# A change to a kernel

A Trainium2 kernel in Tile. Each change is traced through the code before it is run; then its result is given, and at the end why.

## The inputs

From the reference program:

~~~python
D_MODEL = 2048
BATCH = 1
SEQ = 512
DEPTH = 1
DEC_BATCH = 8
DEC_SEQ = 4
PAST_LEN = 1024
PAGE_SIZE = 128
N_BRANCH = 4
BRANCH_W = D_MODEL // N_BRANCH
CHUNK = 128
A_GROUPS = 4
A_GDIM = BRANCH_W // A_GROUPS
CONV_W = 31
H_C = 4
HD = BRANCH_W // H_C
Q_BLOCK = 128
FORGET_BIAS = 3.0
N_MEM = 256
H_M = 4
HD_M = BRANCH_W // H_M
IN_COLS = 12 * BRANCH_W + H_C + N_BRANCH * D_MODEL
ALPHA = (2 * DEPTH) ** 0.25
BETA = (8 * DEPTH) ** -0.25
LN_EPS = 1e-5
kernel_name = 'hybrid_gated_fox_gmlp_conv_step'
_first_inputs = setup_inputs
_narrow_inputs = setup_inputs
~~~

The reference program's inputs, by name, type and shape:

~~~text
x_prompt: float32 [1, 512, 2048]
x_sample: float32 [8, 4, 2048]
mem_prompt: float32 [1, 256, 2048]
cache_k: float32 [1, 80, 128, 4, 128]
cache_v: float32 [1, 80, 128, 4, 128]
cache_logf: float32 [1, 80, 128, 4]
cache_mem_k: float32 [1, 8, 256, 4, 128]
cache_mem_v: float32 [1, 8, 256, 4, 128]
state_conv: float32 [1, 8, 30, 512]
page_table: int32 [8, 8]
w_in: float32 [1, 2048, 14340]
w_mem_k: float32 [1, 2048, 512]
w_mem_v: float32 [1, 2048, 512]
ln_v_g: float32 [1, 512]
ln_v_b: float32 [1, 512]
w_s: float32 [1, 4, 128, 128]
b_s: float32 [1, 4, 128]
w_dw: float32 [1, 31, 512]
b_dw: float32 [1, 512]
ln_c_g: float32 [1, 512]
ln_c_b: float32 [1, 512]
w_pw: float32 [1, 512, 512]
b_pw: float32 [1, 512]
b_f: float32 [1, 4]
w_branch: float32 [1, 4, 512, 2048]
w_out: float32 [1, 2048, 2048]
ln_g: float32 [1, 2048]
ln_b: float32 [1, 2048]
~~~

## The kernel

This version passes the check below. Parts that the changes do not touch are left out, as marked.

~~~python
from contextlib import ExitStack
import concourse.bass as bass
import concourse.tile as tile
from concourse import mybir
from concourse._compat import with_exitstack
F32 = mybir.dt.float32
F32R = mybir.dt.float32r
I32 = mybir.dt.int32
AF = mybir.ActivationFunctionType
ALU = mybir.AluOpType
AX = mybir.AxisListType
D = 2048
BW = 512
KT = D // 128
HALF = 272
NB = 8
NPG = 8
# ... lines 18 to 21 left out
U_A, V_A, G_A, A_B, B_B, G_B, Q_C, K_C, V_C, F_C = [i * BW for i in range(10)]
G_C = F_C + 4
Q_M = G_C + BW
G_M = Q_M + BW
GATE = G_M + BW
class Side:
# ... lines 28 to 36 stand in the diff
        while self.post:
            self.post.pop(0)()
    def _run(self, c):
# ... lines 40 to 43 left out
    def step(self, n):
        n = list(n)
        for i in range(max(n)):
            for c in range(2):
                if i < n[c] and self.q[c] and self._run(c):
                    n[c] = 0
# ... lines 50 to 55 left out
class Piece:
    def __init__(self, **kw):
        self.steps = (2, 1)
        self.after = None
        self.evac = None
        self.__dict__.update(kw)
@with_exitstack
def hybrid_step(ctx: ExitStack, tc: tile.TileContext, I, O):
    nc = tc.nc
    V, S, G, T, SP = nc.vector, nc.scalar, nc.gpsimd, nc.tensor, nc.sync
# ... lines 66 to 78 stand in the diff
        return big.tile(shape, dt, tag="s2", bufs=4, name=nm(n))
    def st(shape, dt=F32, n="st"):
        return big.tile(shape, dt, tag="st", bufs=8, name=nm(n))
    def ps():
        return ps_p.tile([128, 512], F32, tag="ps", name=nm("ps"))
    def accb():
        return acc_p.tile([128, 512], F32, tag="acc", name=nm("acc"))
    def ct(shape, dt=F32, n="c"):
        return const.tile(shape, dt, name=nm(n))
    w_in = I["w_in"][0]
# ... lines 89 to 92 left out
    memp = I["mem_prompt"][0]
    ck = I["cache_k"][0].rearrange("n p h d -> (n p) (h d)")
    cv = I["cache_v"][0].rearrange("n p h d -> (n p) (h d)")
    clf = I["cache_logf"][0].rearrange("n p h -> n (p h)")
    cmk = I["cache_mem_k"][0]
    cmv = I["cache_mem_v"][0]
    side = Side()
    ident = ct([128, 128], n="ident")
    caus = ct([128, 128], n="caus")
    blku = ct([32, 32], n="blku")
# ... lines 103 to 108 stand in the diff
    idx = big.tile([128, 64], I32, tag="ph", bufs=1, name="idx")
    stats = ct([128, 40], n="stats")
    bf8 = ct([8, 1], n="bf8")
    eps = ct([128, 1], n="eps")
    lf = ct([128, 5, 4], n="lf")
    cq = ct([128, 4, 4], n="cq")
    def tri(out, n, sign, op, fill):
        G.affine_select(out=out, in_=out, pattern=[[sign, n]], base=0, channel_multiplier=-sign,
                        compare_op=op, fill=fill)
    def consts_first():
        G.memset(ident, 0.0)
        G.affine_select(out=ident, in_=ident, pattern=[[-1, 128]], base=0, channel_multiplier=1,
                        compare_op=ALU.not_equal, fill=1.0)
    def consts_rest():
        pf = st([128, 1], n="pf")
        G.iota(pf, pattern=[[0, 1]], base=0, channel_multiplier=1, allow_small_or_imprecise_dtypes=True)
        G.dma_start(out=idx, in_=I["page_table"].rearrange("b g -> (b g)").partition_broadcast(128))
        G.memset(eps, EPS)
        V.memset(bf8, 0.0)
        G.dma_start(out=bf8[0:4], in_=I["b_f"].rearrange("o h -> h o"))
# ... lines 129 to 132 left out
        G.affine_select(out=blku, in_=blku, pattern=[[-4, 8], [0, 4]], base=0, channel_multiplier=1,
                        compare_op=ALU.is_ge, fill=0.0)
        V.tensor_copy(out=expd.rearrange("p (h y) -> p h y", h=4), in_=blku.unsqueeze(1).to_broadcast([32, 4, 32]))
        V.tensor_reduce(out=mhead, in_=ident.rearrange("p (h y) -> p h y", h=4), axis=AX.X, op=ALU.add)
        V.memset(ncr.bitcast(F32), 0.0)
        V.tensor_scalar(out=idx, in0=idx, scalar1=128.0, scalar2=pf, op0=ALU.mult, op1=ALU.add)
# ... lines 139 to 142 left out
        for _ in range(6):
# ... lines 144 to 146 left out
        V.tensor_scalar(out=mnew, in0=b[:, 0:32], scalar1=-1.0, scalar2=-NEG, op0=ALU.add, op1=ALU.mult)
        yield
    def t_cconv():
        w = s2([124, 128], n="wdwr")
        G.dma_start(out=w, in_=I["w_dw"][0].rearrange("j (c p) -> (j c) p", p=128))
        c = s2([16, 128], n="cstr")
        for i, k in enumerate(("b_dw", "ln_c_g", "ln_c_b", "b_pw")):
            G.dma_start(out=c[4 * i:4 * i + 4], in_=I[k].rearrange("o (c p) -> (o c) p", p=128))
        for _ in range(4):
            yield
# ... lines 157 to 163 stand in the diff
        B["cst"] = t[:, 124:140]
        yield
    xhl = [None] * 4
    xraw, xsraw = [None] * 4, [None] * 4
    def x_load(kg):
        a = slot([128, 4, 512], n="xr")
        xraw[kg] = a
# ... lines 171 to 182 stand in the diff
    def split(hi, lo, src):
        S.activation(out=hi, in_=src, func=AF.Copy)
        V.tensor_tensor(out=lo, in0=src, in1=hi.bitcast(F32), op=ALU.subtract)
    def split_later(hi, lo, src, e=V):
        S.activation(out=hi, in_=src, func=AF.Copy)
        side.later(lambda: e.tensor_tensor(out=lo, in0=src, in1=hi.bitcast(F32), op=ALU.subtract))
    def x_make(kg, k):
        a, b = xraw[kg], xsraw[kg]
        if k == 0:
            xhl[kg] = (slot([128, 4, 2, HALF], F32R, n="xh"), slot([128, 4, 2, HALF], F32R, n="xl"))
        h, l = xhl[kg]
        for hf in range(2):
            p = ps()
            for j in range(2):
                T.transpose(p[:, j * 128:(j + 1) * 128], a[:, 2 * hf + j, k * 128:(k + 1) * 128], ident)
            T.transpose(p[:, 256:272], b[:, hf, k * 128:(k + 1) * 128], ident[0:16, 0:16])
# ... lines 199 to 208 stand in the diff
            p.st[c] = [accb() for _ in p.parts]
# ... lines 210 to 225 stand in the diff
            p.later = evac_col(p, 0)
    def evac_col(p, c):
        return [p.fn(c, i, p.st[c][i][:, 0:hi - lo]) for i, (lo, hi) in enumerate(p.parts)]
    def std_evac(p):
        for f in p.later + evac_col(p, 1):
            if f:
# ... lines 232 to 243 stand in the diff
                    if done:
                        done()
                p.evac = ev
            pieces.append(p)
# ... lines 248 to 250 left out
    def add_proj(col, fn, done=None, **kw):
        for m in range(2):
            add_pair(w_in[:, col + m * 256:col + (m + 1) * 256], xmov,
                     lambda c, hf, a, m=m: fn(2 * m + c, hf, a), done if m == 1 else None, **kw)
    def tcols(j):
        return j // 2, (j % 2) * 128
    B = {}
    def blk(n):
        B[n] = slot([128, 4, 2, HALF], n=n)
        return B[n]
    def lazy(n):
        return B[n] if n in B else blk(n)
    tasks = {}
    def ev_qc(c, hf, a):
        S.activation(out=lazy("qc")[:, c, hf, :], in_=a, func=AF.Copy, scale=QS)
    def ev_kc(c, hf, a):
        V.tensor_copy(out=lazy("kc")[:, c, hf, :], in_=a)
    def ev_vc(c, hf, a):
        S.activation(out=lazy("vcT")[:, c, hf, :], in_=a, func=AF.Copy)
    def tok_major(src, j, bank):
        n = 32 if j == 4 else 128
        if j == 4:
            sm = s2([128, 4, 32], n="sm")
            G.tensor_copy(out=sm.rearrange("p c (x y) -> p c x y", x=2), in_=src[:, :, :, 256:272])
        for c in range(4):
            if j == 4:
                i = sm[:, c, :]
            else:
                hf, o = tcols(j)
                i = src[:, c, hf, o:o + 128]
            T.transpose(bank[0:n, c * 128:(c + 1) * 128], i, ident)
# ... lines 282 to 290 left out
    def t_vtok():
        B["vt"] = slot([128, 4, 512], n="vt")
        for j in range(5):
            n = 32 if j == 4 else 128
            b = ps()
            tok_major(B["vcT"], j, b)
            d = vsC if j == 4 else B["vt"][:, j, :]
            V.tensor_copy(out=d, in_=b[0:n])
# ... lines 299 to 308 stand in the diff
        for kt in range(KT):
            for mp in range(2):
                for hf in range(2):
                    T.matmul(out=p.acc[hf][0:8, 0:HALF], lhsT=p.w[:, kt, :],
# ... lines 313 to 322 left out
        V.tensor_copy(out=zs, in_=zf[:, :, 256:272])
# ... lines 324 to 336 left out
        V.tensor_scalar(out=a, in0=z, scalar1=-1.0, scalar2=None, op0=ALU.mult)
        V.tensor_tensor(out=a, in0=a, in1=z, op=ALU.max)
        S.activation(out=e, in_=a, func=AF.Exp, scale=-1.0)
        V.tensor_scalar(out=u, in0=e, scalar1=1.0, scalar2=None, op0=ALU.add)
        S.activation(out=l, in_=u, func=AF.Ln)
        yield
        V.tensor_scalar(out=m, in0=u, scalar1=1.0, scalar2=None, op0=ALU.is_equal)
        V.tensor_scalar(out=a, in0=u, scalar1=-1.0, scalar2=None, op0=ALU.add)
        V.tensor_tensor(out=a, in0=a, in1=m, op=ALU.add)
        V.reciprocal(out=a, in_=a)
        V.tensor_tensor(out=l, in0=l, in1=a, op=ALU.mult)
        V.tensor_tensor(out=l, in0=l, in1=m, op=ALU.add)
        V.tensor_tensor(out=l, in0=l, in1=e, op=ALU.mult)
        V.tensor_scalar(out=z, in0=z, scalar1=0.0, scalar2=None, op0=ALU.min)
        V.tensor_tensor(out=lf, in0=z, in1=l, op=ALU.subtract)
        SP.dma_start(out=O["lfp"].rearrange("(j p) h -> p j h", p=128), in_=lf[:, 0:4, :])
        SP.dma_start(out=O["lfs"], in_=lf[0:32, 4, :])
# ... lines 354 to 359 left out
        lv = lf[:, 0:4, :].rearrange("p j h -> p (j h)")
        T.matmul(out=b[:, 0:16], lhsT=tt[:, 0:128], rhs=lv, start=True, stop=True)
        T.matmul(out=b[:, 16:32], lhsT=tt[:, 128:256], rhs=lv, start=True, stop=True)
        tot = st([128, 4, 4], n="tot")
        V.tensor_copy(out=cq.rearrange("p j h -> p (j h)"), in_=b[:, 0:16])
        V.tensor_copy(out=tot.rearrange("p j h -> p (j h)"), in_=b[:, 16:32])
# ... lines 366 to 374 left out
        V.tensor_scalar(out=nt, in0=b[0:4], scalar1=-1.0, scalar2=None, op0=ALU.mult)
# ... lines 376 to 385 left out
        V.tensor_reduce(out=nmx[:, 0:groups], in_=P, axis=AX.X, op=ALU.max, negate=True)
# ... lines 387 to 393 left out
    def t_attn_c():
        q, k, vt = B["qc"], B["kc"], B["vt"]
        jobs = [(h, qt) for h in range(4) for qt in range(4)]
        Ps, PTs = {}, {}
# ... lines 398 to 416 left out
        def st_t(h, qt):
# ... lines 418 to 422 left out
            PT = s2([128, 512], n="PT")
            S.activation(out=PT[:, 0:n], in_=b[:, 0:n], func=AF.Copy)
            PTs[h, qt] = PT
        def st_v(h, qt):
            hf, o = tcols(qt)
            PT = PTs.pop((h, qt))
# ... lines 429 to 434 left out
        for i in range(n + 2):
# ... lines 436 to 440 left out
            if 0 <= i - 1 < n:
                st_t(*jobs[i - 1])
                yield
# ... lines 444 to 572 stand in the diff
                T.transpose(b[:, pg * 128:(pg + 1) * 128], L[:, o:o + 128], ident)
            for pg in range(pc):
                d = PT[:, kc * pc + pg, :, 0:16].rearrange("p b (h t) -> p b h t", h=4)
                i = b[:, pg * 128:(pg + 1) * 128].rearrange("p (h b t) -> p b h t", h=4, b=8)
                if pg % 2:
                    V.tensor_copy(out=d, in_=i)
                else:
                    S.activation(out=d, in_=i, func=AF.Copy)
# ... lines 581 to 587 stand in the diff
        def final(g, Oa):
            b = ps()
# ... lines 590 to 597 left out
        for i, (g, pg) in enumerate(vo):
            if pg == 0:
                ob = ps()
            vr = vl.pop(i)
# ... lines 602 to 682 stand in the diff
            mem["k"] = [s2([128, 512], n="mk") for _ in range(2)]
            for j in range(2):
                S.activation(out=mem["k"][j], in_=mem["a", 0, j], func=AF.Copy)
                SP.dma_start(out=O["mkp"][j * 128:(j + 1) * 128], in_=mem["k"][j])
# ... lines 687 to 698 left out
    def t_attn_m():
        q, mkv = B["qm"], B["mkv"]
        jobs = [(h, hf) for h in range(4) for hf in range(2)]
        Ps, PTs = {}, {}
# ... lines 703 to 740 left out
    def ev_gate(n, br, wait=()):
        tmp = {}
        def fn(c, hf, a):
            if br not in B:
                side.finish(*[tasks[t] for t in wait])
                B[br] = (slot([128, 4, 2, HALF], F32R, n="bh"), slot([128, 4, 2, HALF], F32R, n="bl"))
            if c % 2 == 0 and hf == 0:
                tmp[0] = kt_t([128, 2, 2, HALF], n="sg")
            sg = tmp[0][:, c % 2, hf, :]
            S.activation(out=sg, in_=a, func=AF.Sigmoid)
            V.tensor_tensor(out=sg, in0=a, in1=sg, op=ALU.mult)
            def rest():
                V.tensor_tensor(out=sg, in0=sg, in1=B[n][:, c, hf, :], op=ALU.mult)
                split(B[br][0][:, c, hf, :], B[br][1][:, c, hf, :], sg)
            return rest
        return fn
    hacc = [None] * 4
    def add_gates(i, br, first, afters=None):
        for m in range(8):
            sgs = {}
            def ev_sig(c, hf, a, sgs=sgs):
                if not sgs:
                    sgs[0] = kt_t([128, 2, 2, HALF], n="gs")
                S.activation(out=sgs[0][:, c, hf, :], in_=a, func=AF.Sigmoid)
            def ev_prod(c, hf, a, sgs=sgs, m=m):
                mt = 2 * m + c
                if hacc[mt // 4] is None:
                    hacc[mt // 4] = slot([128, 4, 2, HALF], n="h")
                hd = hacc[mt // 4][:, mt % 4, hf, :]
                s = sgs[0][:, c, hf, :]
                if first:
                    V.tensor_tensor(out=hd, in0=a, in1=s, op=ALU.mult)
                else:
                    V.tensor_tensor(out=s, in0=a, in1=s, op=ALU.mult)
                    G.tensor_tensor(out=hd, in0=hd, in1=s, op=ALU.add)
            col = GATE + i * D + m * 256
            add_pair(w_in[:, col:col + 256], xmov, ev_sig, after=afters if m == 7 else None)
            add_pair(w_branch[i, :, m * 256:(m + 1) * 256], [lambda: flat(B[br])], ev_prod)
    def ev_va(c, hf, a):
        S.activation(out=lazy("va")[:, c, hf, :], in_=a, func=AF.Gelu_apprx_tanh)
    def ev_ua(c, hf, a):
        S.activation(out=lazy("ua")[:, c, hf, :], in_=a, func=AF.Gelu_apprx_tanh)
    def t_a():
# ... lines 784 to 786 left out
        lng, lnb = cA[:, 1024:1536], cA[:, 1536:2048]
        wsS = cA[0:32, 2048:2176].rearrange("p (g b t) -> p g b t", g=4, b=8)
# ... lines 789 to 800 stand in the diff
        for j in range(5):
            n = 32 if j == 4 else 128
            b = ps()
            tok_major(B["va"], j, b)
            V.bn_stats(out=stt[0:n, j], in_=b[0:n])
# ... lines 806 to 811 stand in the diff
        yield
        for j in (4, 0, 1, 2, 3):
            n = 32 if j == 4 else 128
            d = vs if j == 4 else vt[:, j]
# ... lines 816 to 825 left out
        V.tensor_copy(out=wsT, in_=b)
        yield
        rep = s2([128, 32], n="rep")
        V.tensor_copy(out=rep.rearrange("p (b t) -> p b t", b=8), in_=ident[:, 0:4].unsqueeze(1).to_broadcast([128, 8, 4]))
        b = ps()
        T.matmul(out=b[0:32, 0:512], lhsT=rep, rhs=wsT, start=True, stop=True)
        w4 = s2([32, 4, 4], n="w4")
        V.tensor_copy(out=w4, in_=b[0:32, 0:512].rearrange("p (g t) -> p g t", g=4)[:, :, 0:4])
# ... lines 834 to 855 left out
        V.tensor_tensor(out=t, in0=b[:, 0:128].rearrange("p (g b t) -> p g b t", g=4, b=8),
                        in1=bsb[:, :, 0:4].unsqueeze(2).to_broadcast([128, 4, 8, 4]), op=ALU.add)
        uv = u[:, :, :, 256:272]
        V.tensor_tensor(out=uv, in0=t.rearrange("p g (x b) t -> p g x (b t)", x=2), in1=uv, op=ALU.mult)
        yield
    def ev_ab(c, hf, a):
        S.activation(out=lazy("ab")[:, c, hf, :], in_=a, func=AF.Copy)
# ... lines 863 to 868 left out
        S.activation(out=sg, in_=a, func=AF.Sigmoid)
        ab = B["ab"][:, c, hf, :]
        V.tensor_tensor(out=B["hb"][:, c, 30 + hf * 256:30 + (hf + 1) * 256], in0=ab[:, 0:256], in1=sg[:, 0:256],
                        op=ALU.mult)
        V.tensor_tensor(out=B["hs"][:, c, 4 * hf:4 * hf + 4, 30:34],
                        in0=ab[:, 256:272].rearrange("p (b t) -> p b t", b=4),
                        in1=sg[:, 256:272].rearrange("p (b t) -> p b t", b=4), op=ALU.mult)
    def t_b():
        hb, hs = B["hb"], B["hs"]
        wdw, cst = B["wdw"], B["cst"]
# ... lines 879 to 897 left out
        S.activation(out=o, in_=b[0:30], func=AF.Copy)
        SP.dma_start(out=O["cvp"], in_=o)
# ... lines 900 to 975 left out
        S.activation(out=sg, in_=a, func=AF.Sigmoid)
        V.tensor_tensor(out=lazy("gb")[:, c, hf, :], in0=a, in1=sg, op=ALU.mult)
# ... lines 978 to 981 left out
        V.scalar_tensor_tensor(out=o, in0=a, scalar=B["cst"][:, 12 + c:13 + c], in1=B["gb"][:, c, hf, :], op0=ALU.add,
                               op1=ALU.mult)
# ... lines 984 to 994 left out
    def fin_x(g, j):
        def go():
            t = fin["x", g, j] = slot([128, D], n="xa")
            if j == 2:
                SP.dma_start(out=t[0:32], in_=xs)
            else:
                SP.dma_start(out=t, in_=xp[(2 * g + j) * 128:(2 * g + j + 1) * 128])
            if "st" not in fin:
                fin["st"] = slot([128, 3, 8, 6], n="fst")
        return go
    def fin_p(k):
        def go():
            fin[k] = slot([128, D], n=k)
            SP.dma_start(out=fin[k], in_=I[k][0].partition_broadcast(128))
        return go
# ... lines 1010 to 1032 left out
    def t_ln(g):
# ... lines 1034 to 1051 left out
        for j in js:
            n, mv, r = par[j]
            x = fin["x", g, j]
            for q in range(4):
# ... lines 1056 to 1067 left out
                else:
                    SP.dma_start(out=d, in_=xq)
                for _ in range(4 - g):
                    yield 1
# ... lines 1072 to 1111 stand in the diff
        add_pair(I["w_pw"][0][:, m * 256:(m + 1) * 256], [lambda: flat(B["yhl"])],
                 lambda c, hf, a, m=m: ev_pw(2 * m + c, hf, a))
    add_gates(1, "brB", False, [h_split(0), h_split(1), h_split(2), None])
    marks["out"] = len(pieces)
# ... lines 1116 to 1133 stand in the diff
        for i, p in enumerate(pieces):
            p.i = i
        nload, nconv = 0, 0
        def load():
            nonlocal nload
            pieces[nload].load(pieces[nload])
            nload += 1
        def conv():
# ... lines 1142 to 1169 stand in the diff
                mm_k(pieces[i], pieces[i].mov(), c, k)
            side.flush()
            if j == 11:
# ... lines 1173 to 1187 stand in the diff
                p.after()
        pieces[-1].evac()
        side.finish(*side.q[0])
        side.finish(*[g for q in side.q for g in list(q)])
# ... lines 1192 to 1198 left out
def kernel(**inputs):
# ... lines 1200 to 1210 left out
    for i, shape in enumerate(_OUTS):
        outs.append(nc.dram_tensor(f"out_{i}_dram", shape, _mybir.dt.float32, kind="ExternalOutput").ap())
# ... lines 1213 to 1231 left out
~~~

## The check

Each version is built for the chip and then run in the instruction-level simulator with its race detector on. The run must end, and the outputs must be finite and agree with the reference within bounds. A version can fail by a data race, a semaphore race, a deadlock, NaN or inf, wrong values, a read of memory that it has not written, or a refusal by the build. The simulator fills memory that was never written with NaN and refuses most reads of bytes that still belong to an earlier tile. Tile gives a tile its slot at its first write; tiles of one tag take their slots in the order in which the code first writes them, while other ready work may be reordered; a deadlock over slots is found when the kernel is built.

## Change 1, to the kernel above

~~~diff
--- before.py
+++ after.py
@@ -28,9 +28,14 @@
     def __init__(self):
         self.q = ([], [])
         self.post = []
+        self.vec = None
     def add(self, gen, chain):
         self.q[chain].append(gen)
         return gen
+    def vector(self, n):
+        for _ in range(n):
+            if self.vec and next(self.vec, self) is self:
+                self.vec = None
     def later(self, f):
         self.post.append(f)
     def flush(self):
@@ -66,13 +71,14 @@
     const = ctx.enter_context(tc.tile_pool(name="const", bufs=1))
     big = ctx.enter_context(tc.tile_pool(name="big", bufs=1))
     acc_p = ctx.enter_context(tc.tile_pool(name="acc", bufs=4, space=bass.MemoryType.PSUM))
+    dram = ctx.enter_context(tc.tile_pool(name="dram", bufs=1, space=bass.MemoryType.DRAM))
     ps_p = ctx.enter_context(tc.tile_pool(name="ps", bufs=4, space=bass.MemoryType.PSUM))
     cnt = [0]
     def nm(p):
         cnt[0] += 1
         return f"{p}{cnt[0]}"
     def slot(shape, dt=F32, n="slot"):
-        return big.tile(shape, dt, tag="slot", bufs=17, name=nm(n))
+        return big.tile(shape, dt, tag="slot", bufs=18, name=nm(n))
     def kt_t(shape, dt=F32, n="kt"):
         return big.tile(shape, dt, tag="kt", bufs=3, name=nm(n))
     def s2(shape, dt=F32, n="s2"):
@@ -103,6 +109,7 @@
     expd = ct([32, 128], n="expd")
     mnew = ct([128, 32], n="mnew")
     mhead = ct([128, 4], n="mhead")
+    cqr = ct([128, 1], n="cqr")
     vsC = ct([64, 512], n="vsC")[32:64]
     ncr = ct([128, 256], F32R, n="ncr")
     nsel = ct([128, 2, 4], F32R, n="nsel")
@@ -157,7 +164,7 @@
         b = ps()
         T.transpose(b[:, 0:124], w, ident[0:124, 0:124])
         T.transpose(b[:, 128:144], c, ident[0:16, 0:16])
-        t = big.tile([128, 140], F32, tag="ph", bufs=1, name="wdwc")
+        t = big.tile([128, 140], F32, tag="wdw", bufs=1, name="wdwc")
         V.tensor_copy(out=t[:, 0:124], in_=b[:, 0:124])
         V.tensor_copy(out=t[:, 124:140], in_=b[:, 128:144])
         B["wdw"] = t[:, 0:124].rearrange("p (j c) -> p j c", j=31)
@@ -171,12 +178,12 @@
         if kg:
             SP.dma_start(out=a, in_=xp[:, kg * 512:(kg + 1) * 512].rearrange("(j p) c -> p j c", p=128))
             return
-        p = pieces[0]
-        p.raw = big.tile([128, 4, 256], F32, tag="raw", bufs=3, name=nm("raw"))
+        for p in pieces[0:2]:
+            p.raw = big.tile([128, 2, 256], F32, tag="raw", bufs=5, name=nm("raw"))
         for k in range(4):
             SP.dma_start(out=a[:, :, k * 128:(k + 1) * 128],
                          in_=xp[:, k * 128:(k + 1) * 128].rearrange("(j p) c -> p j c", p=128))
-            SP.dma_start(out=p.raw[:, k], in_=p.src[k * 128:(k + 1) * 128])
+            SP.dma_start(out=pieces[k // 2].raw[:, k % 2], in_=w_in[k * 128:(k + 1) * 128, Q_C:Q_C + 256])
     def xs_load(kg):
         xsraw[kg] = kt_t([16, 2, 512], n="xsr")
         SP.dma_start(out=xsraw[kg], in_=xs[:, kg * 512:(kg + 1) * 512].rearrange("(j p) c -> p j c", p=16))
@@ -199,10 +206,10 @@
             split(h[:, k, hf, :], l[:, k, hf, :], p[:, 0:HALF])
     pieces = []
     def std_load(p):
-        p.raw = big.tile([128, 4, 256], F32, tag="raw", bufs=3, name=nm("raw"))
+        p.raw = big.tile([128, 2, 256], F32, tag="raw", bufs=5, name=nm("raw"))
         SP.dma_start(out=p.raw, in_=p.src.rearrange("(k p) c -> p k c", p=128))
     def std_conv(p):
-        p.w = big.tile([128, 2, 4, 256], F32R, tag="whl", bufs=3, name=nm("whl"))
+        p.w = big.tile([128, 2, 2, 256], F32R, tag="whl", bufs=4, name=nm("whl"))
         split_later(p.w[:, 0], p.w[:, 1], p.raw, G if marks["dw"] <= p.i < marks["pw"] else V)
     def mm_k(p, mv, c, k):
         if p.first and k == 0:
@@ -210,16 +217,17 @@
         for wp, mp in ((0, 0), (0, 1), (1, 0)):
             for i, (lo, hi) in enumerate(p.parts):
                 T.matmul(out=p.st[c][i][:, 0:hi - lo], lhsT=p.w[:, wp, k, c * 128:(c + 1) * 128],
-                         rhs=mv[mp][:, k, lo:hi], start=p.first and k == 0 and wp == 0 and mp == 0,
-                         stop=p.last and k == 3 and wp == 1)
+                         rhs=mv[mp][:, p.k0 + k, lo:hi], start=p.first and k == 0 and wp == 0 and mp == 0,
+                         stop=p.last and k == 1 and wp == 1)
     def std_mm(p):
         mv = p.mov()
+        n = p.steps
+        if marks["dw"] <= p.i < marks["pw"] and pieces[p.i - 1].last:
+            n = (n[0], 0)
+        side.step(n)
+        side.vector(rate(p.i))
         for c in range(2):
-            n = p.steps
-            if c == 0 and marks["dw"] <= p.i < marks["pw"] and pieces[p.i - 1].last:
-                n = (n[0], 0)
-            side.step(n)
-            for k in range(4):
+            for k in range(2):
                 mm_k(p, mv, c, k)
             side.flush()
         if p.last:
@@ -232,12 +240,12 @@
                 f()
     def add_pair(src, movs, fn, done=None, parts=((0, HALF), (HALF, 2 * HALF)), steps=(2, 1), after=None):
         s = {}
-        n = len(movs)
+        n = 2 * len(movs)
         for g in range(n):
-            p = Piece(src=src[g * 512:(g + 1) * 512], mov=movs[g], first=g == 0, last=g == n - 1, st=s, fn=fn,
-                      load=std_load, conv=std_conv, mm=std_mm, parts=parts, steps=steps)
-            if after:
-                p.after = after[g]
+            p = Piece(src=src[g * 256:(g + 1) * 256], mov=movs[g // 2], k0=2 * (g % 2), first=g == 0, last=g == n - 1,
+                      st=s, fn=fn, load=std_load, conv=std_conv, mm=std_mm, parts=parts, steps=steps)
+            if after and g % 2:
+                p.after = after[g // 2]
             if p.last:
                 def ev(p=p):
                     std_evac(p)
@@ -299,10 +307,10 @@
             SP.dma_start(out=O["vs"] if j == 4 else O["vp"][j * 128:(j + 1) * 128], in_=d)
             yield
     def f_load(p):
-        p.raw = big.tile([128, 16, 4], F32, tag="raw", bufs=3, name=nm("raw"))
+        p.raw = big.tile([128, 16, 4], F32, tag="raw", bufs=5, name=nm("raw"))
         SP.dma_start(out=p.raw, in_=w_in[:, F_C:F_C + 4].rearrange("(k p) c -> p k c", p=128))
     def f_conv(p):
-        p.w = big.tile([128, 16, 8], F32R, tag="whl", bufs=3, name=nm("whl"))
+        p.w = big.tile([128, 16, 8], F32R, tag="whl", bufs=4, name=nm("whl"))
         split(p.w[:, :, 0:4], p.w[:, :, 4:8], p.raw)
     def f_mm(p):
         p.acc = [accb(), accb()]
@@ -444,129 +452,161 @@
             if i < n:
                 st_s(*jobs[i])
                 yield
-    PGS = ((7, 6, 5, 4, 3, 2, 1, 0), (7, 6, 5, 4))
-    def t_decode(q, npg, load_k, load_v, fox):
+    qscr = {k: dram.tile([32, 512], F32, name="q" + k) for k in ("qc", "qm")}
+    S_ = {}
+    def t_qtok(k):
+        b = ps()
+        tok_major(B[k], 4, b)
+        yield
+        t = s2([32, 512], n="qt")
+        V.tensor_copy(out=t, in_=b[0:32])
+        SP.dma_start(out=qscr[k], in_=t)
+        if k == "qc":
+            side.vec = v_scores()
+        yield
+    def v_scores():
+        batches = [("qc", b, NPG) for b in range(3)] + [("qm", b, 2) for b in range(8)] + \
+                  [("qc", b, NPG) for b in range(3, 8)]
+        S_["qc"] = kt_t([128, 1056], n="L")
+        kr = kt_t([128, 2, 512], n="kr")
+        qb = slot([128, 4, 512], n="qb")
+        pages = [(k, b, pg, i) for i, (k, b, n) in enumerate(batches) for pg in range(n)]
+        done = {"qc": 0, "qm": 0}
+        def load_page(n):
+            if n < len(pages):
+                k, b, pg, _ = pages[n]
+                if k == "qc":
+                    gpage(kr[:, n % 2], ck, b, pg)
+                else:
+                    SP.dma_start(out=kr[:, n % 2], in_=cmk[b, pg * 128:(pg + 1) * 128].rearrange("p h d -> p (h d)"))
+        def load_q(i, t):
+            if i < len(batches):
+                k, b, _ = batches[i]
+                r = b * 4 + t
+                SP.dma_start(out=qb[:, t], in_=qscr[k][r:r + 1].rearrange("o c -> (o c)").partition_broadcast(128))
+        load_page(0)
+        for t in range(4):
+            load_q(0, t)
+        for _ in range(24):
+            yield
+        for n, (k, b, pg, i) in enumerate(pages):
+            if k == "qm" and k not in S_:
+                S_[k] = s2([128, 256], n="Lm")
+            for t in range(4):
+                for h in range(4):
+                    o = pg * 128 + h * 32 + b * 4 + t
+                    junk = S_["junk"] if "junk" in S_ else S_.setdefault("junk", ct([128, 128], n="junk"))
+                    V.tensor_tensor_reduce(out=junk, in0=kr[:, n % 2, h * 128:(h + 1) * 128],
+                                           in1=qb[:, t, h * 128:(h + 1) * 128], op0=ALU.mult, op1=ALU.add, scale=1.0,
+                                           scalar=0.0, accum_out=S_[k][:, o:o + 1])
+                    yield
+                if t == 0:
+                    load_page(n + 1)
+                if t == 0 and pg == 0 and i:
+                    load_q(i, 3)
+                if t and pg == batches[i][2] - 1:
+                    load_q(i + 1, t - 1)
+            if pg == batches[i][2] - 1:
+                done[k] += 1
+                if done[k] == 8:
+                    tasks["d" + k] = side.add(t_decode(k), 0)
+    def t_new():
+        while any(tasks["f"] in c for c in side.q):
+            yield
+        L = S_["qc"]
+        prep = kt_t([128, 1088], n="prep")
+        b = ps()
+        T.matmul(out=b[:, 0:4], lhsT=expd, rhs=lf[0:32, 4, :], start=True, stop=True)
+        t4 = st([128, 4], n="t4")
+        V.tensor_tensor(out=t4, in0=b[:, 0:4], in1=mhead, op=ALU.mult)
+        V.tensor_reduce(out=cqr, in_=t4, axis=AX.X, op=ALU.add)
+        nl = prep[0:32, 0:128]
+        V.tensor_scalar(out=nl.rearrange("p (h y) -> p h y", h=4),
+                        in0=lf[0:32, 4, :].unsqueeze(2).to_broadcast([32, 4, 32]), scalar1=-1.0, scalar2=None,
+                        op0=ALU.mult)
+        qn = prep[:, 128:256].rearrange("p (h y) -> p h y", h=4)
+        kn = prep[:, 256:384].rearrange("p (h y) -> p h y", h=4)
+        for d, sr in ((qn, B["qc"]), (kn, B["kc"])):
+            V.tensor_copy(out=d.rearrange("p h (x y) -> p h x y", x=2), in_=sr[:, :, :, 256:272])
+        yield
+        b = ps()
+        T.matmul(out=b[:, 0:32], lhsT=nl, rhs=blku, start=True, stop=False)
+        for h in range(4):
+            T.matmul(out=b[32 * h:32 * h + 32, 0:32], lhsT=qn[:, h], rhs=kn[:, h], start=False, stop=True)
+        V.scalar_tensor_tensor(out=L[:, NPG * 128:NPG * 128 + 32], in0=b[:, 0:32], scalar=cqr, in1=mnew, op0=ALU.add,
+                               op1=ALU.add)
+        yield
+    def t_bias():
+        L = S_["qc"]
+        idxl = st([64, 1], I32, n="idxl")
+        G.dma_start(out=idxl, in_=I["page_table"].rearrange("b (g o) -> (b g) o", o=1))
+        gl = s2([64, 512], n="gl")
+        G.indirect_dma_start(out=gl, out_offset=None, in_=clf,
+                             in_offset=bass.IndirectOffsetOnAxis(ap=idxl[:, 0:1], axis=0))
+        prep = kt_t([128, 1088], n="prep")
+        ts = prep[:, 0:256]
+        G.memset(ts, 1.0)
+        tri(ts[:, 0:128], 128, -1, ALU.is_gt, 0.0)
+        for _ in range(3):
+            yield 1
+        b = ps()
+        for h in range(4):
+            T.transpose(b[:, h * 64:(h + 1) * 64], gl.rearrange("p (s h) -> p h s", h=4)[:, h, :], ident[0:64, 0:64])
+        lp, ls = prep[:, 256:512], prep[:, 512:768]
+        V.tensor_copy(out=lp, in_=b[:, 0:256])
+        lpv, lsv = [t.rearrange("p (y g) -> p g y", g=NPG) for t in (lp, ls)]
+        V.memset(lsv[:, NPG - 1], 0.0)
+        for g in range(NPG - 2, -1, -1):
+            V.tensor_tensor(out=lsv[:, g], in0=lsv[:, g + 1], in1=lpv[:, g + 1], op=ALU.add)
+        yield 1
+        b = ps()
+        T.matmul(out=b[:, 0:256], lhsT=ts[:, 0:128], rhs=lp, start=True, stop=False)
+        T.matmul(out=b[:, 0:256], lhsT=ts[:, 128:256], rhs=ls, start=False, stop=True)
+        lv = L[:, 0:NPG * 128].rearrange("p (g y t) -> p g y t", g=NPG, t=4)
+        V.tensor_tensor(out=lv, in0=lv,
+                        in1=b[:, 0:256].rearrange("p (y g) -> p g y", g=NPG).unsqueeze(3).to_broadcast([128, NPG, 32, 4]),
+                        op=ALU.add)
+        yield 1
+    def t_decode(k):
+        q, L = B[k], S_[k]
+        fox = k == "qc"
+        npg = NPG if fox else 2
+        nv = 2 if fox else 1
         pc = min(npg, 4)
-        nch = npg // pc
-        nk = pc * 128
-        hp = 4 // pc
-        tot = npg * 128 + (32 if fox else 0)
-        L = kt_t([128, tot], n="L")
-        Qz = kt_t([128, 1056], n="Qz")
-        G.memset(Qz, 0.0)
-        for g in range(2):
-            V.tensor_copy(out=Qz[:, g * 528:(g + 1) * 528].rearrange("p (b y) -> p b y", y=132)[:, :, 0:128]
-                          .rearrange("p b (h y) -> p b h y", h=4)[:, :, :, 0:4],
-                          in_=q[:, :, g, 256:272].rearrange("p h (b t) -> p b h t", b=4))
-        order = [(kc, b) for kc in range(nch) for b in range(8)]
-        loaded = {0: load_k(*order[0])}
-        bank = [None]
-        pend = []
-        def qk(kt, kc, b):
-            if b == 0:
-                bank[0] = ps()
-            for h in range(4):
-                T.matmul(out=bank[0][32 * h:32 * h + 32, 0:nk], lhsT=Qz[:, b * 128 + h * 32:b * 128 + h * 32 + 32],
-                         rhs=kt[:, h, :], start=b == 0, stop=b == 7)
-            if b == 7:
-                V.tensor_copy(out=L[:, kc * nk:(kc + 1) * nk], in_=bank[0][:, 0:nk])
-        for i, (kc, b) in enumerate(order):
-            if i + 1 < len(order):
-                loaded[i + 1] = load_k(*order[i + 1])
-            kr = loaded.pop(i)
-            kt = (slot if pc == 4 else kt_t)([128, 4, nk], n="KT")
-            for h0 in range(0, 4, hp):
-                tb = ps()
-                for x in range(hp):
-                    for pg in range(pc):
-                        o = x * nk + pg * 128
-                        T.transpose(tb[:, o:o + 128], kr[:, pg, (h0 + x) * 128:(h0 + x + 1) * 128], ident)
-                kv = kt[:, h0:h0 + hp, :].rearrange("p h k -> p (h k)")
-                if (h0 // hp) % 2:
-                    V.tensor_copy(out=kv, in_=tb)
-                else:
-                    S.activation(out=kv, in_=tb, func=AF.Copy)
-                if pend and h0 == hp:
-                    qk(*pend.pop())
-                yield
-            pend.append((kt, kc, b))
-        yield 1
-        qk(*pend.pop())
-        yield 1
         if fox:
-            while "f" not in tasks or any(tasks["f"] in c for c in side.q):
-                yield 1
-            cqr = st([128, 1], n="cqr")
-            t4 = st([128, 4], n="t4")
-            b = ps()
-            T.matmul(out=b[:, 0:4], lhsT=expd, rhs=lf[0:32, 4, :], start=True, stop=True)
-            V.tensor_tensor(out=t4, in0=b[:, 0:4], in1=mhead, op=ALU.mult)
-            V.tensor_reduce(out=cqr, in_=t4, axis=AX.X, op=ALU.add)
-            yield
-            prep = slot([128, 2176], n="prep")
-            nl = prep[0:32, 0:128]
-            V.tensor_scalar(out=nl.rearrange("p (h y) -> p h y", h=4),
-                            in0=lf[0:32, 4, :].unsqueeze(2).to_broadcast([32, 4, 32]), scalar1=-1.0, scalar2=None,
-                            op0=ALU.mult)
-            qn = prep[:, 128:256].rearrange("p (h y) -> p h y", h=4)
-            kn = prep[:, 256:384].rearrange("p (h y) -> p h y", h=4)
-            for d, sr in ((qn, q), (kn, B["kc"])):
-                V.tensor_copy(out=d.rearrange("p h (x y) -> p h x y", x=2), in_=sr[:, :, :, 256:272])
-            yield 1
-            b = ps()
-            T.matmul(out=b[:, 0:32], lhsT=nl, rhs=blku, start=True, stop=False)
-            for h in range(4):
-                T.matmul(out=b[32 * h:32 * h + 32, 0:32], lhsT=qn[:, h], rhs=kn[:, h], start=False, stop=True)
-            V.scalar_tensor_tensor(out=L[:, npg * 128:tot], in0=b[:, 0:32], scalar=cqr, in1=mnew, op0=ALU.add,
-                                   op1=ALU.add)
-            yield
-            idxl = st([64, 1], I32, n="idxl")
-            G.dma_start(out=idxl, in_=I["page_table"].rearrange("b (g o) -> (b g) o", o=1))
-            gl = prep[0:64, 384:896]
-            G.indirect_dma_start(out=gl, out_offset=None, in_=clf,
-                                 in_offset=bass.IndirectOffsetOnAxis(ap=idxl[:, 0:1], axis=0))
-            tm = kt_t([128, 1024], F32R, n="tm")
-            ts_ = prep[:, 896:1024]
-            G.memset(ts_, 1.0)
-            tri(ts_, 128, -1, ALU.is_gt, 0.0)
-            G.memset(tm[:, 0:896].bitcast(F32), 1.0)
-            V.tensor_copy(out=tm[:, 896:1024], in_=ts_)
-            yield 1
-            b = ps()
-            for h in range(4):
-                T.transpose(b[:, h * 64:(h + 1) * 64], gl.rearrange("p (s h) -> p h s", h=4)[:, h, :], ident[0:64, 0:64])
-            lp = prep[:, 1024:1280].rearrange("p (h b g) -> p h b g", h=4, b=8)
-            S.activation(out=lp.rearrange("p h b g -> p (h b g)"), in_=b[:, 0:256], func=AF.Copy)
-            lr = slot([128, 2, 8, 128], F32R, n="lr")
-            for pg in range(8):
-                src = lp[:, :, :, pg].unsqueeze(3).to_broadcast([128, 4, 8, 4])
-                split_later(lr[:, 0, pg].rearrange("p (h b t) -> p h b t", b=8, h=4),
-                            lr[:, 1, pg].rearrange("p (h b t) -> p h b t", b=8, h=4), src)
-                if pg % 2:
-                    yield 1
-            yield 1
-            for kc in range(nch):
-                b = ps()
-                for pg in PGS[kc]:
-                    i = pg - 4 * kc
-                    w = 512 if i > 3 else (i + 1) * 128
-                    r = tm[:, 0:512] if i > 3 else tm[:, 512 + (3 - i) * 128:1024]
-                    for hl in range(2):
-                        T.matmul(out=b[:, 0:w], lhsT=lr[:, hl, pg], rhs=r, start=pg == PGS[kc][0] and hl == 0,
-                                 stop=pg == PGS[kc][-1] and hl == 1)
-                lv = L[:, kc * nk:(kc + 1) * nk]
-                V.scalar_tensor_tensor(out=lv, in0=b[:, 0:nk], scalar=cqr, in1=lv, op0=ALU.add, op1=ALU.add)
-                yield
+            yield from t_bias()
+        for kc in range(npg // pc):
+            b = ps()
+            for pg in range(pc):
+                o = (kc * pc + pg) * 128
+                T.transpose(b[:, pg * 128:(pg + 1) * 128], L[:, o:o + 128], ident)
+            d = L[:, kc * pc * 128:(kc + 1) * pc * 128]
+            if fox:
+                V.tensor_scalar(out=d, in0=b[:, 0:pc * 128], scalar1=cqr, scalar2=None, op0=ALU.add)
+            else:
+                V.tensor_copy(out=d, in_=b[:, 0:pc * 128])
             yield 1
         scale = softmax(L.rearrange("p (g n) -> p g n", g=1))
         yield 1
         scale()
         yield 1
-        PT = slot([128, npg, 8, 32], n="PTs")
+        vo = [(g, pg) for g in range(2) for pg in range(npg)]
+        vl = {}
+        def load_v(i):
+            if i < len(vo):
+                g, pg = vo[i]
+                vl[i] = slot([128, 4, 512], n="vr")
+                if fox:
+                    for j in range(4):
+                        gpage(vl[i][:, j], cv, 4 * g + j, pg)
+                else:
+                    SP.dma_start(out=vl[i], in_=cmv[4 * g:4 * g + 4, pg * 128:(pg + 1) * 128]
+                                 .rearrange("b p h d -> p b (h d)"))
+        for i in range(nv):
+            load_v(i)
+        PT = (slot if fox else s2)([128, npg, 8, 32], n="PTs")
         G.memset(PT[:, :, :, 16:32], 0.0)
-        vo = [(g, pg) for g in range(2) for pg in range(npg)]
-        vl = {i: load_v(*vo[i]) for i in range(2)}
-        for kc in range(nch):
+        for kc in range(npg // pc):
             b = ps()
             for pg in range(pc):
                 o = (kc * pc + pg) * 128
@@ -581,7 +621,7 @@
             yield 1
         if fox:
             b = ps()
-            T.transpose(b[0:32, 0:128], L[:, npg * 128:tot], ident)
+            T.transpose(b[0:32, 0:128], L[:, npg * 128:npg * 128 + 32], ident)
             PnT = s2([64, 128], n="PnT")[32:64]
             V.tensor_copy(out=PnT, in_=b[0:32, 0:128])
         yield 1
@@ -602,81 +642,58 @@
             for j in range(4):
                 T.matmul(out=ob[32 * j:32 * j + 32, :], lhsT=PT[:, pg, 4 * g + j, :], rhs=vr[:, j, :], start=pg == 0,
                          stop=pg == npg - 1)
-            if i + 2 < len(vo):
-                vl[i + 2] = load_v(*vo[i + 2])
+            load_v(i + nv)
             if ready and pg == 1:
                 final(*ready)
             if pg == npg - 1:
                 Oa = s2([128, 512], n="Oall")
                 V.tensor_copy(out=Oa, in_=ob)
                 ready = (g, Oa)
-            yield 1
-            yield 1
+            for _ in range(4 - nv):
+                yield 1
         final(*ready)
         yield
     def gpage(dst, src, b, pg):
         j = b * NPG + pg
         G.indirect_dma_start(out=dst, out_offset=None, in_=src,
                              in_offset=bass.IndirectOffsetOnAxis(ap=idx[:, j:j + 1], axis=0))
-    def gather_k(kc, b):
-        t = slot([128, 4, 512], n="kr")
-        for pg in range(4):
-            gpage(t[:, pg], ck, b, kc * 4 + pg)
-        return t
-    def gather_v(g, pg):
-        t = slot([128, 4, 512], n="vr")
-        for j in range(4):
-            gpage(t[:, j], cv, 4 * g + j, pg)
-        return t
-    def mload_k(kc, b):
-        t = slot([128, 2, 512], n="mkr")
-        SP.dma_start(out=t, in_=cmk[b].rearrange("(g p) h d -> p g (h d)", p=128))
-        return t
-    def mload_v(g, pg):
-        t = slot([128, 4, 512], n="mvr")
-        SP.dma_start(out=t, in_=cmv[4 * g:4 * g + 4, pg * 128:(pg + 1) * 128].rearrange("b p h d -> p b (h d)"))
-        return t
     def ev_qm(c, hf, a):
         S.activation(out=lazy("qm")[:, c, hf, :], in_=a, func=AF.Copy, scale=QS)
     mem = {}
     def m_load(p):
-        p.raw = big.tile([128, 2, 512], F32, tag="raw", bufs=3, name=nm("raw"))
-        SP.dma_start(out=p.raw, in_=p.src.rearrange("(k p) c -> p k c", p=128))
-        if p.wi == 0:
-            if p.kp == 0:
+        p.raw = big.tile([128, 512], F32, tag="raw", bufs=5, name=nm("raw"))
+        SP.dma_start(out=p.raw, in_=p.src)
+        if p.wi == 0 and p.kt % 2 == 0:
+            if p.kt == 0:
                 mem["ring"] = slot([128, 4, 2, 256], n="mr")
-            t = mem["ring"][:, p.kp % 4]
-            SP.dma_start(out=t, in_=memp[:, p.kp * 256:(p.kp + 1) * 256].rearrange("(j p) c -> p j c", p=128))
-            mem["r", p.kp] = t
+            t = mem["ring"][:, p.kt // 2 % 4]
+            SP.dma_start(out=t, in_=memp[:, p.kt * 128:(p.kt + 2) * 128].rearrange("(j p) c -> p j c", p=128))
+            mem["r"] = t
     def m_conv(p):
-        p.w = big.tile([128, 2, 2, 512], F32R, tag="whl", bufs=3, name=nm("whl"))
+        p.w = big.tile([128, 2, 512], F32R, tag="whl", bufs=4, name=nm("whl"))
         split_later(p.w[:, 0], p.w[:, 1], p.raw)
-        if p.wi == 0:
-            t = mem.pop(("r", p.kp))
+        if p.wi == 0 and p.kt % 2 == 0:
+            t = mem["ring"][:, p.kt // 2 % 4]
             b = ps()
             for k in range(2):
                 for j in range(2):
                     T.transpose(b[:, (2 * k + j) * 128:(2 * k + j + 1) * 128], t[:, j, k * 128:(k + 1) * 128], ident)
-            if p.kp == 0:
+            if p.kt == 0:
                 mem["T"] = slot([128, 2, 2, 512], F32R, n="mT")
-            m = mem["T"][:, p.kp % 2]
+            m = mem["T"][:, p.kt // 2 % 2]
             split_later(m[:, 0], m[:, 1], b)
-            mem["t", p.kp] = m
     def m_mm(p):
-        side.step(p.steps)
-        m = mem["t", p.kp]
-        if p.kp == 0:
+        side.step(p.steps if p.wi == 0 else (0, 0))
+        side.vector(rate(p.i) if p.wi == 0 else 0)
+        m = mem["T"][:, p.kt // 2 % 2]
+        if p.kt == 0:
             for j in range(2):
                 mem["a", p.wi, j] = accb()
-        for k in range(2):
-            for j in range(2):
-                for mp, wp in ((0, 0), (0, 1), (1, 0)):
-                    T.matmul(out=mem["a", p.wi, j], lhsT=m[:, mp, (2 * k + j) * 128:(2 * k + j + 1) * 128],
-                             rhs=p.w[:, wp, k, :], start=p.kp == 0 and k == 0 and mp == 0 and wp == 0,
-                             stop=p.kp == 7 and k == 1 and mp == 1)
+        for j in range(2):
+            for mp, wp in ((0, 0), (0, 1), (1, 0)):
+                T.matmul(out=mem["a", p.wi, j], lhsT=m[:, mp, (2 * (p.kt % 2) + j) * 128:(2 * (p.kt % 2) + j + 1) * 128],
+                         rhs=p.w[:, wp], start=p.kt == 0 and mp == 0 and wp == 0, stop=p.kt == 15 and mp == 1)
         side.flush()
-        if p.wi == 1:
-            mem.pop(("t", p.kp))
     def m_evac(p):
         if p.wi == 0:
             B["mkv"] = slot([128, 2048], n="mkv")
@@ -789,12 +806,8 @@
         SP.dma_start(out=cA[:, 512:1024], in_=I["b_s"].rearrange("o g t -> (o g t)").partition_broadcast(128))
         SP.dma_start(out=lng, in_=I["ln_v_g"][0].partition_broadcast(128))
         SP.dma_start(out=lnb, in_=I["ln_v_b"][0].partition_broadcast(128))
-        wr = s2([128, 4, 128], n="wsr")
-        SP.dma_start(out=wr, in_=I["w_s"][0].rearrange("g t s -> t g s"))
-        G.affine_select(out=wr, in_=wr, pattern=[[0, 4], [-1, 128]], base=0, channel_multiplier=1,
-                        compare_op=ALU.is_ge, fill=0.0)
         vt = slot([128, 4, 512], n="vta")
-        vs = s2([32, 512], n="vsa")
+        vs = kt_t([32, 512], n="vsa")
         stt = stats[:, 0:30].rearrange("p (j s) -> p j s", j=5)
         mv = stats[:, 30:40].rearrange("p (j s) -> p j s", j=5)
         V.memset(mv, 1.0)
@@ -806,6 +819,10 @@
             S.activation(out=vs if j == 4 else vt[:, j], in_=b[0:n], func=AF.Copy)
             V.bn_aggr(out=mv[0:n, j], in_=stt[0:n, j])
             yield
+        wr = s2([128, 4, 128], n="wsr")
+        SP.dma_start(out=wr, in_=I["w_s"][0].rearrange("g t s -> t g s"))
+        G.affine_select(out=wr, in_=wr, pattern=[[0, 4], [-1, 128]], base=0, channel_multiplier=1,
+                        compare_op=ALU.is_ge, fill=0.0)
         rstd = st([128, 5], n="rstd")
         S.activation(out=rstd, in_=mv[:, :, 1], func=AF.Sqrt, bias=eps)
         V.reciprocal(out=rstd, in_=rstd)
@@ -1072,40 +1089,42 @@
         for d, xq in behind:
             S.dma_start(out=d, in_=xq)
     def qc_done():
-        tasks["dk"] = side.add(t_decode(B["qc"], NPG, gather_k, gather_v, True), 0)
+        side.add(t_qtok("qc"), 1)
     def kc_done():
         tasks["ko"] = side.add(t_kout(), 1)
+        side.add(t_new(), 1)
     def vc_done():
         tasks["vt"] = side.add(t_vtok(), 1)
         tasks["ac"] = side.add(t_attn_c(), 1)
     def qm_done():
-        tasks["dm"] = side.add(t_decode(B["qm"], 2, mload_k, mload_v, False), 0)
+        side.add(t_qtok("qm"), 0)
     add_proj(Q_C, ev_qc, qc_done)
-    fp = Piece(load=f_load, conv=f_conv, mm=f_mm)
+    fp = Piece(load=f_load, conv=f_conv, mm=f_mm, last=True)
     fp.evac = lambda: f_evac(fp)
     pieces.append(fp)
     add_proj(K_C, ev_kc, kc_done)
     add_proj(V_C, ev_vc, vc_done)
-    add_proj(Q_M, ev_qm)
-    for kp in range(8):
+    add_proj(Q_M, ev_qm, qm_done)
+    for kt in range(KT):
         for wi, w in enumerate(("w_mem_k", "w_mem_v")):
-            p = Piece(load=m_load, conv=m_conv, mm=m_mm, wi=wi, kp=kp, src=I[w][0][kp * 256:(kp + 1) * 256])
-            if kp == 7:
+            p = Piece(load=m_load, conv=m_conv, mm=m_mm, wi=wi, kt=kt, last=kt == KT - 1, src=I[w][0][kt * 128:(kt + 1) * 128])
+            if kt == KT - 1:
                 p.evac = lambda p=p: m_evac(p)
             pieces.append(p)
-    marks = {"qm": len(pieces) - 16}
-    add_proj(V_A, ev_va, lambda: tasks.__setitem__("a", side.add(t_a(), 1)))
+    marks = {}
+    add_proj(V_A, ev_va, lambda: tasks.__setitem__("a", side.add(t_a(), 0)))
     add_proj(U_A, ev_ua, lambda: B.__setitem__("ua_done", 1))
-    add_proj(G_C, ev_gate("qc", "brC", ("dk", "ac")))
-    add_gates(2, "brC", True)
-    add_proj(G_M, ev_gate("qm", "brM", ("dm", "am")))
+    add_proj(G_A, ev_gate("ua", "brA", ("a",)))
+    marks["gates"] = len(pieces)
+    add_gates(0, "brA", True)
+    add_proj(G_M, ev_gate("qm", "brM", ("am", "dqm")))
     add_gates(3, "brM", False)
     marks["conv"] = len(pieces)
     add_proj(A_B, ev_ab)
     add_proj(B_B, ev_bb, lambda: tasks.__setitem__("b", side.add(t_b(), 1)))
-    marks["dw"] = len(pieces) + 4
-    add_proj(G_A, ev_gate("ua", "brA", ("a",)))
-    add_gates(0, "brA", False)
+    marks["dw"] = len(pieces) + 8
+    add_proj(G_C, ev_gate("qc", "brC", ("ac", "dqc")))
+    add_gates(2, "brC", False)
     add_proj(G_B, ev_gb)
     marks["pw"] = len(pieces)
     for m in range(2):
@@ -1116,18 +1135,19 @@
     for g in range(2):
         for m in range(8):
             add_pair(w_out[:, m * 256:(m + 1) * 256], hmov, ev_out(g), done_out(g, m), parts=OPARTS[g:g + 1], steps=(1, 1))
+    def rate(i):
+        return 5
     at = {
-        marks["qm"]: qm_done,
         marks["conv"]: lambda: side.add(t_cconv(), 1),
         marks["pw"]: lambda: side.finish(tasks["b"]),
         marks["out"]: h_split(3),
-        marks["out"] + 1: fin_x(0, 0),
-        marks["out"] + 2: fin_x(0, 1),
-        marks["out"] + 3: fin_x(0, 2),
-        marks["out"] + 8: fin_p("ln_g"),
-        marks["out"] + 12: fin_p("ln_b"),
-        marks["out"] + 22: fin_x(1, 0),
-        marks["out"] + 26: fin_x(1, 1),
+        marks["out"] + 2: fin_x(0, 0),
+        marks["out"] + 4: fin_x(0, 1),
+        marks["out"] + 6: fin_x(0, 2),
+        marks["out"] + 16: fin_p("ln_g"),
+        marks["out"] + 24: fin_p("ln_b"),
+        marks["out"] + 44: fin_x(1, 0),
+        marks["out"] + 52: fin_x(1, 1),
     }
     with tc.manual_schedule():
         n = len(pieces)
@@ -1142,28 +1162,31 @@
             nonlocal nconv
             pieces[nconv].conv(pieces[nconv])
             nconv += 1
-            while nload < min(nconv + 2, n):
+            while nload < min(nconv + 4, n):
                 load()
         consts_first()
         xs_load(0)
         x_load(0)
-        nload = 1
+        nload = 2
         for kg in (1, 2):
             xs_load(kg)
             x_load(kg)
             load()
-        seq = [(i, k) for i in range(4) for k in range(4)]
-        p = pieces[0]
-        p.w = big.tile([128, 2, 4, 256], F32R, tag="whl", bufs=3, name=nm("whl"))
-        nconv = 1
+        seq = [(i, k) for i in range(8) for k in range(2)]
+        nconv = 2
+        for p in pieces[0:2]:
+            p.w = big.tile([128, 2, 2, 256], F32R, tag="whl", bufs=4, name=nm("whl"))
+        def first(k):
+            p = pieces[k // 2]
+            split(p.w[:, 0, k % 2], p.w[:, 1, k % 2], p.raw[:, k % 2])
         x_make(0, 0)
-        split(p.w[:, 0, 0], p.w[:, 1, 0], p.raw[:, 0])
+        first(0)
         x_load(3)
         for j, (i, k) in enumerate(seq):
             if j + 1 < len(seq):
-                x_make(*seq[j + 1])
+                x_make((j + 1) // 4, (j + 1) % 4)
             if j < 3:
-                split(p.w[:, 0, j + 1], p.w[:, 1, j + 1], p.raw[:, j + 1])
+                first(j + 1)
             if k == 1:
                 conv()
             for c in range(2):
@@ -1173,15 +1196,15 @@
                 consts_rest()
             if j == 3:
                 xs_load(3)
-        pieces[3].later = evac_col(pieces[3], 0)
+        pieces[7].later = evac_col(pieces[7], 0)
         tasks["mn"] = side.add(t_mnew(), 1)
-        for i in range(4, n):
+        for i in range(8, n):
             p = pieces[i]
             if i and pieces[i - 1].evac:
                 pieces[i - 1].evac()
             if i in at:
                 at[i]()
-            while nconv <= min(i + 2, n - 1):
+            while nconv <= min(i + 3, n - 1):
                 conv()
             p.mm(p)
             if p.after:
~~~

### Trace

1. Hunks in order.
- `Side`: `vec` and `vector(n)`, a generator advanced n times.
- Pools: DRAM pool; `slot` 17 to 18 bufs.
- Constants: `cqr` moves to const; `wdwc` leaves tag `ph` for tag `wdw`.
- Pieces halve: `raw` becomes [128,2,256] with 5 bufs, `whl` [128,2,2,256] with 4; `add_pair` uses `n = 2 * len(movs)` and `k0`. `std_mm` steps once, then calls `side.vector`.
- Decode: queries go to DRAM `qscr`; scores come from `tensor_tensor_reduce`; `t_new`, `t_bias`, new `t_decode`.
- Memory pieces go one kt each. In `t_a`, `wr` moves later and `vs` goes to `kt`.
- Order: `G_A` and gates 0 move before `G_M`; `G_C` and gates 2 go into the dw window. Marks double; startup uses eight pieces.

2. Space per partition. `raw` 3×4096 to 5×2048 is −2048; `whl` 3×8192 to 4×4096 is −8192. `slot` is +8704 and `junk` +512. `ph` falls from 560 to 256 while `wdw` adds 560, so +256. `cqr` adds one small padded column. `kt` stays 4352, since `prep` of 1088 floats equals [2,2,272]. The net is about −700 bytes before padding of the small tiles, so no growth of note. PSUM stays 4+4 banks.

3. Do the two DRAM tiles share one buffer? They are named "qqc" and "qqm". `ct` makes many live tiles in a bufs=1 pool with only `name` differing, so names separate them. Closed.

4. Startup. `x_load(0)` fills `pieces[k // 2].raw[:, k % 2]` from rows k·128 of `Q_C`, the first pair's source. `seq` is 8×2. At j=0, `x_make(0,1)` and `first(1)`; piece 0 uses `mv[..][:, 0]`. At j=7, piece 3, k=1 gives `k0 + k` = 3 of kg 1, made by `x_make(1,3)` at j=6. At j=15, piece 7 is kg 3, k 3. `pieces[7].later` is the last of the pair. Closed.

5. `raw` at j=1: `conv()` of piece 2 loads 4, 5 and 6, yet `first(3)` is emitted only at j=2. Is that a cycle? The SP load waits for the scalar and vector split, whose input was loaded by earlier SP DMAs, and `x_load(3)` precedes too. Nothing in that split needs a later SP load. At i=8 two convs run before a flush (10, 11); load 15 waits on piece 10's subtract, which follows the matmuls of piece 8, already loaded. In steady state, conv i+3 loads i+7 while raws i+3 to i+7 are live: five. `whl` holds i to i+3: four. No cycle.

6. Memory pieces. `m_conv` at even kt transposes two k-tiles into `mem["T"][:, p.kt // 2 % 2]`. The pair lasts four pieces and conv runs three ahead, so two halves suffice. For kt=15, columns are (2+j)·128 and stop falls on `mp == 1`, the last triple. Four accumulators, four `acc` banks. Closed.

7. Score timing. Piece indices: Q_C 0–15, f 16, K_C 17–32, V_C 33–48, Q_M 49–64, memory 65–96, V_A 97–112, U_A 113–128, G_A 129–144, gates 0 145–224, G_M 225–240, gates 3 241–320, A_B 321–336, B_B 337–352, G_C from 353. With `t_mnew` ahead on chain 1, `side.vec` is set near piece 18. Five advances per call, with one call per two memory pieces, gives about 63 calls by piece 96.
- The qm query reads start on batch 2's last page, about call 79; `t_qtok("qm")` is queued at 65 on chain 0. Written first.
- `tasks["dqm"]` needs 24+640 advances, call 133, about piece 167; it is first looked up near 233.
- `tasks["dqc"]` needs 24+1280, call 261, about piece 294; looked up near 361. No missing key.

8. Buffer rotation. Page n+1 goes to the other half of `kr` after page n's t=0, when page n−1 has been consumed. On a batch's last page, t=1,2,3 load rows 0,1,2 of the next batch; row 3 is loaded after t=0 of the new batch, eight reductions before use. No stale row.

9. Are all bytes of L written? `o = pg * 128 + h * 32 + b * 4 + t` covers 0–1023 over eight batches and 0–255 for qm; `t_new` writes 1024–1055 on all partitions. `t_decode` for qc starts only after `done[k] == 8`; `t_new` ran on chain 1 long before. `cqr` is written there too. Is `S_["qc"]` there for `t_new`? The first `side.vector` call sets it, and `t_new` follows `t_kout`. Covered.

10. Bias. `gl` transposes give [s, (h b g)]. `ts[:,0:128]` keeps p>i, the within-page suffix; `ts[:,128:256]` is ones times `ls`, the sum of later pages, with the last page zeroed. It is added over `p g y t` before transposition, and `cqr` after, per (h,b,t) partition. One PSUM input per vector instruction, which the Trainium skill's PSUM page requires. In the in-place transposes, all four reads of a chunk precede its overwrite. Values agree.

11. `tensor_tensor_reduce`: two SBUF inputs, both from partition 0, hence one quadrant; the vector page's hang needs differing quadrants. Its accumulator output is SBUF fp32. Legal by what the Trainium skill states; it gives no rule on this builder call.

12. `kt`: L and `kr` hold two of three. `prep`, `vsa`, `sg` and `gs` each take the third. `ev_gate` finishes `t_a` before its first `kt_t`. During `t_bias`, `kr` is done, leaving L, `prep` and one `gs`. Three suffice.

13. `slot`, 18. Pieces 113–128: xhl 8, qb, qc, kc, vt, qm, mkv, va, ua, vta, and `cA` (its allocation is left out): at most 18. Gates 0: 8+qb+qc+qm+brA 2+hacc 4 = 17, plus one `vr` (nv=1): at most 18. Piece 294 on: 8+qc+4+brM 2+two `vr`+PTs = 18. `ab` comes after brM ends; hb/hs lines are left out, but decode ends near 340, before B_B's evacuation near 345. It fits, each time.

14. `s2`, 4: `Lm` appears near piece 115 while `t_a` and the attention run. With two for attention, `sm`, `wr` or `rep` is the fourth; whether `wsT` is an `s2` tile is left out. `cA[:, 0:512]` has no printed user. Open, not shown to fail.

15. `wdwc` no longer waits on `idx`, which the value gathers read past piece 321. `afters` fire at odd g, after both halves of each xhl, so early reuse is closed.

16. Weighing: no printed line gives a fault. The riskiest new access is the DRAM round trip of `qscr` read by `load_q`; `side.vec = v_scores()` placed after the store closes it for qc, and step 7's count for qm. The remaining risk is a slot cycle in `s2` or `slot`, where counts meet the limit. The forecast is a pass.

Verdict before the run: it passes the check (chance of passing: 69 in 100).

### Result

The version passed the check.

## Why change 1 passed

A near version deadlocked:

~~~text
DeadlockException: Deadlock detected!
Tile raw1270_12673 (needed by I-12674, InstDMACopy from kernel.py::210) is waiting for a slot of tag 'raw' of pool 'big' (bufs=5); all of that tag's slots are held by raw1247_12447, raw1257_12506, raw1259_12535, raw1263_12582, raw1265_12611.
Tile wdwc_12643 (needed by I-12644, InstTensorCopy from kernel.py::168) is waiting for a slot of tag 'ph' of pool 'big' (bufs=1); all of that tag's slots are held by idx_79.
If the tiles on a line above must be live at the same time, raise bufs= for their tag or give some of them another tag.
  line 1251, in kernel: with _tile.TileContext(nc) as tc:
~~~

From that version to this one:

~~~diff
--- before.py
+++ after.py
@@ -165,5 +165,5 @@
         T.transpose(b[:, 0:124], w, ident[0:124, 0:124])
         T.transpose(b[:, 128:144], c, ident[0:16, 0:16])
-        t = big.tile([128, 140], F32, tag="ph", bufs=1, name="wdwc")
+        t = big.tile([128, 140], F32, tag="wdw", bufs=1, name="wdwc")
         V.tensor_copy(out=t[:, 0:124], in_=b[:, 0:124])
         V.tensor_copy(out=t[:, 124:140], in_=b[:, 128:144])
~~~

The most fragile place is the buffer of `wdwc`. In the kernel before the change, it shared one-buffer tag `ph` with `idx`. This was safe because `ev_gate("qc", "brC", ("dk", "ac"))` finished the fox decode before `marks["conv"]`, so every gather through `idx` preceded `t_cconv` in the code.

The change moves that gate behind `marks["conv"]`, to pieces 353 on. Recounted, scoring ends near piece 294, `t_decode("qc")` runs to about 340, and `t_cconv` starts at 321, writing `wdwc` after four yields. Value gathers through `gpage` that read `idx` are still to be issued.

In the near version, `wdwc_12643` waits for `ph`, "held by idx_79". The waiting InstTensorCopy sits in VectorE's queue, whose order `tc.manual_schedule()` fixes. Likely the remaining gathers need `vr` slots freed by later decode matmuls, which stand in TensorE's order behind projection matmuls whose weights are split by vector work behind the copy. Unconverted pieces keep all five `raw` buffers, so `raw1270_12673` waits too.

`tag="wdw"` removes the edge: `wdwc` no longer needs the release of `idx`. The deciding rule, from the message and the code, is that a one-buffer tag frees only after its holder's last access, here a read of `idx`. The near build gave no program.

On a chip. No chip run of this version is shown, and a pass in the simulator leaves that open.

The trace in hindsight. The forecast was right. Step 15 decided it: it names the removed wait on `idx` and value gathers reading past piece 321. Step 16 ranked the `qscr` round trip as riskiest instead; the near version failed on the tag.

Recounted: 664 advances give call 133, 1304 give call 261 at piece 294, SBUF nets −768 bytes before `cqr`, and every piece range holds. 

Step 13 rested partly on left-out lines (`cA`, `hb`, `hs`, end of `t_attn_m`), step 14 on the left-out `wsT`, and step 3 inferred that names separate DRAM tiles. The pass settles the doubts over `s2` and `slot` cycles in this build.

To carry over. When a change moves a task later in a kernel, check every one-buffer tag shared by a tile it reads and a tile another task writes: if, with each engine's order fixed by `tc.manual_schedule()`, the second tile's first write now comes before the first tile's last reader, the build can deadlock, and splitting the tag, raising `bufs=` or moving the write behind that reader cures it.
